# A change to a kernel

A Trainium2 kernel in Tile. Each change is traced through the code before it is run; then its result is given, and at the end why.

## The inputs

From the reference program:

~~~python
D_MODEL = 1024
BATCH = 1
SEQ = 1024
DEPTH = 2
N_MIXERS = 2
HEAD_DIM_A = 64
DIL_GROUPS = ((128, 1), (512, 4), (2048, 16))
HEADS_PER_GROUP_A = 6
N_HEADS_A = HEADS_PER_GROUP_A * len(DIL_GROUPS)
WIDTH_A = N_HEADS_A * HEAD_DIM_A
N_BUCKETS = 32
T5_MAX_DISTANCE = 1024
N_HEADS_B = 16
QK_NOPE_DIM = 64
QK_ROPE_DIM = 32
V_HEAD_DIM = 64
Q_LORA_RANK = 256
KV_LORA_RANK = 128
WIDTH_B = N_HEADS_B * V_HEAD_DIM
IN_B = Q_LORA_RANK + KV_LORA_RANK + QK_ROPE_DIM + WIDTH_B
ROPE_THETA = 10000.0
Q_BLOCK = 128
DEPTH_A = (DEPTH + N_MIXERS - 1) // N_MIXERS
DEPTH_B = DEPTH // N_MIXERS
DEEPNORM_ALPHA = (2.0 * DEPTH) ** 0.25
DEEPNORM_BETA = (8.0 * DEPTH) ** -0.25
LN_EPS = 1e-5
RMS_EPS = 1e-6
NEG_INF = -1e30
kernel_name = "hybrid_dilated_mla_encoder"
_drawn_inputs = setup_inputs
def setup_inputs(seed: int = 0) -> dict:
    key = jax.random.key(seed)
    ks = jax.random.split(key, 20)
    nrm = jax.random.normal
    D = D_MODEL
    x = nrm(ks[0], (BATCH, SEQ, D), jnp.float32)
    c = nrm(ks[1], (BATCH, D), jnp.float32)
    rel_bias = 0.2 * nrm(ks[2], (N_BUCKETS, N_HEADS_A), jnp.float32)
    ada_w = 0.5 * D ** -0.5 * nrm(ks[3], (DEPTH, D, 3 * D), jnp.float32)
    ada_b = 0.02 * nrm(ks[4], (DEPTH, 3 * D), jnp.float32)
    ln_g = 1.0 + 0.05 * nrm(ks[5], (DEPTH, D), jnp.float32)
    ln_b = 0.02 * nrm(ks[6], (DEPTH, D), jnp.float32)
    a_w_in = D ** -0.5 * nrm(ks[7], (DEPTH_A, D, 4 * WIDTH_A), jnp.float32)
    a_w_in = a_w_in.at[:, :, 2 * WIDTH_A:3 * WIDTH_A].multiply(DEEPNORM_BETA)
    a_w_out = DEEPNORM_BETA * WIDTH_A ** -0.5 * nrm(ks[8], (DEPTH_A, WIDTH_A, D), jnp.float32)
    b_w_in = D ** -0.5 * nrm(ks[9], (DEPTH_B, D, IN_B), jnp.float32)
    b_q_norm = 1.0 + 0.05 * nrm(ks[10], (DEPTH_B, Q_LORA_RANK), jnp.float32)
    b_w_uq = Q_LORA_RANK ** -0.5 * nrm(ks[11], (DEPTH_B, Q_LORA_RANK, N_HEADS_B * (QK_NOPE_DIM + QK_ROPE_DIM)), jnp.float32)
    b_kv_norm = 1.0 + 0.05 * nrm(ks[12], (DEPTH_B, KV_LORA_RANK), jnp.float32)
    b_w_ukv = KV_LORA_RANK ** -0.5 * nrm(ks[13], (DEPTH_B, KV_LORA_RANK, N_HEADS_B, QK_NOPE_DIM + V_HEAD_DIM), jnp.float32)
    b_w_ukv = b_w_ukv.at[..., QK_NOPE_DIM:].multiply(DEEPNORM_BETA).reshape(
        DEPTH_B, KV_LORA_RANK, N_HEADS_B * (QK_NOPE_DIM + V_HEAD_DIM))
    b_w_out = DEEPNORM_BETA * WIDTH_B ** -0.5 * nrm(ks[14], (DEPTH_B, WIDTH_B, D), jnp.float32)
    return {"x": x, "c": c, "rel_bias": rel_bias, "ada_w": ada_w, "ada_b": ada_b,
            "ln_g": ln_g, "ln_b": ln_b, "a_w_in": a_w_in, "a_w_out": a_w_out,
            "b_w_in": b_w_in, "b_q_norm": b_q_norm, "b_w_uq": b_w_uq, "b_kv_norm": b_kv_norm,
            "b_w_ukv": b_w_ukv, "b_w_out": b_w_out}
def setup_inputs(seed=0):
    import zlib
    import numpy as np
    out = dict(_drawn_inputs(seed))
    spreads = {}
    factors = {'c': 4.708,
     'rel_bias': 8.0,
     'ada_w': 4.559,
     'ada_b': 8.0,
     'a_w_in': 8.0,
     'a_w_out': 8.0,
     'b_w_in': 5.026,
     'b_q_norm': 8.0,
     'b_w_uq': 8.0,
     'b_kv_norm': 8.0,
     'b_w_ukv': 3.494,
     'b_w_out': 5.159}
    for name, (base, spread) in spreads.items():
        noise = np.random.default_rng([zlib.crc32(name.encode()), seed]).standard_normal(out[name].shape)
        drawn = base * np.exp(spread * noise) if base else spread * noise
        out[name] = __import__('jax').numpy.asarray(drawn.astype(out[name].dtype))
    for name, factor in factors.items():
        out[name] = (out[name] * factor).astype(out[name].dtype)
    return out
~~~

## The kernel

This version passes the check below. Parts that the changes do not touch are left out, as marked.

~~~python
import itertools
import math
import numpy as np
import concourse.bass as bass
import concourse.tile as tile
from concourse import mybir
F32 = mybir.dt.float32
F32R = mybir.dt.float32r
AF = mybir.ActivationFunctionType
ALU = mybir.AluOpType
AX = mybir.AxisListType
PSUM = bass.MemoryType.PSUM
DRAM = bass.MemoryType.DRAM
P = 128
S = 1024
D = 1024
NK = D // P
NPAIR_A = 9
NPAIR_B = 8
ALPHA = math.sqrt(2.0)
NEG = -1e30
MAX_F = 3.0e38
SHARE = (7, 5, 7, 7, 7, 7, 7, 7)
ZEROS = (10, 2, 4, 4)
AHEAD = 1.08
HALVES = (slice(0, 512), slice(512, 1024))
LAST = (slice(0, 512), slice(512, 768), slice(768, 1024))
FIXED = {mybir.EngineType.PE, mybir.EngineType.SP}
ORDERED = FIXED | {mybir.EngineType.Activation, mybir.EngineType.DVE}
def f32(ap):
    return ap.bitcast(F32)
def weave(*gens):
    live = [[g, 0.0, float(total)] for g, total in gens]
    while live:
        it = min(live, key=lambda e: e[1] / e[2])
        try:
            it[1] += next(it[0])
        except StopIteration:
            live.remove(it)
def steps(gen, n):
    for _ in itertools.islice(gen, n):
        yield 1.0
def chain(*gens):
    for g in gens:
        yield from g
class Trunk:
    def __init__(self, nc, tc, A, out):
        self.nc, self.tc, self.A, self.out = nc, tc, A, out
        self.n = 0
        self.bias = {}
    def nm(self, s):
        self.n += 1
        return f"{s}_{self.n}"
    def gt(self, dt=F32, name="g", shape=(P, 1024)):
        return self.G.tile(list(shape), dt, tag="g", name=self.nm(name))
    def ht(self, dt=F32, name="h", shape=(P, 1024)):
        return self.H.tile(list(shape), dt, tag="h", name=self.nm(name))
    def bank(self, name="b"):
        return self.PS.tile([P, 512], F32, tag="b", name=self.nm(name))
    def mm3(self, out, wh, wl, xh, xl, start, stop):
        mm = self.nc.tensor.matmul
        mm(out, wh, xh, start=start, stop=False)
        mm(out, wh, xl, start=False, stop=False)
        mm(out, wl, xh, start=False, stop=stop)
    def w_load(self, src, width=1024):
        t = self.gt(F32, "wraw")
        self.nc.sync.dma_start(t[:, :width], src)
        return t
    def w_split(self, raw, width=1024, lo_engine=None):
        h, l = self.gt(F32R, "wh"), self.gt(F32R, "wl")
        self.nc.scalar.activation(h[:, :width], raw[:, :width], AF.Copy)
        (lo_engine or self.nc.gpsimd).tensor_tensor(l[:, :width], raw[:, :width], f32(h[:, :width]), op=ALU.subtract)
        return h, l
    def run(self):
        nc, tc, A = self.nc, self.tc, self.A
        with tc.tile_pool(name="C", bufs=1) as self.C, tc.tile_pool(name="G", bufs=33) as self.G, tc.tile_pool(
            name="DR", bufs=1, space=DRAM
        ) as self.DR:
            self.PS_cm = tc.tile_pool(name="PS", bufs=8, space=PSUM)
            self.PS = self.PS_cm.__enter__()
            self.PB_cm = tc.tile_pool(name="PB", bufs=1, space=PSUM)
            with tc.tile_pool(name="KP", bufs=1) as self.KP:
# ... lines 83 to 87 left out
            with tc.manual_schedule(engines=FIXED):
                with tc.tile_pool(name="M", bufs=1) as self.M, tc.tile_pool(name="H", bufs=14) as self.H, tc.tile_pool(
                    name="BS", bufs=1
                ) as self.BS:
                    self.layer_a_gate()
                    self.b_in = self.layer_b_in()
                    self.layer_a_out()
                    for _ in self.b_in:
                        pass
                    with tc.manual_schedule(engines=ORDERED):
                        self.layer_b_attention()
                    self.layer_b_out()
                    self.PB_cm.__exit__(None, None, None)
    def consts(self):
        nc, A = self.nc, self.A
        C = self.C
        self.ident = C.tile([P, P], F32, name="ident")
        self.ones = C.tile([P, 1], F32, name="ones")
        nc.gpsimd.memset(self.ones, 1.0)
        self.ones_r = C.tile([P, P], F32R, name="ones_r")
        self.eps = C.tile([P, 2], F32, name="eps")
        nc.gpsimd.memset(self.eps[:, 0:1], 1e-5)
        nc.gpsimd.memset(self.eps[:, 1:2], 1e-6)
        self.sc = C.tile([P, NK], F32, name="sc")
        self.bcol = C.tile([P, NK, 2], F32, name="bcol")
        self.mcol = C.tile([P, NK, 2], F32, name="mcol")
        self.bcol1 = C.tile([P, 4, NK], F32, name="bcol1")
        self.mcol1 = C.tile([P, 2, NK], F32, name="mcol1")
        self.stat = [C.tile([P, 2, 6, 8], F32, name=f"stat{g}") for g in range(3)]
    def startup(self):
        nc, A, KP = self.nc, self.A, self.KP
        sync = nc.sync
        zt = self.gt(F32R, "zeros")
        nc.vector.memset(f32(zt)[:, 0:640], 0.0)
        pz = self.bank("pz")
        def zeros(n):
            for _ in range(n):
                nc.tensor.matmul(pz, zt[:, 0:P], zt[:, P : P + 512], start=True, stop=True)
# ... lines 126 to 128 left out
        def load_ada(dd):
            t = [self.gt(F32, "ada") for _ in range(2)]
            for j in range(2):
                sync.dma_start(t[j], A["ada_ss0"][dd, :, j * 1024 : (j + 1) * 1024])
            return t
        def load_x(dd, parts=(slice(0, 1024),)):
            t = self.gt(F32, "xc")
            for sl in parts:
                sync.dma_start(t[:, sl], A["xt"][dd][:, sl])
            return t
        def load_d(dd):
            adas[dd], xcs[dd] = load_ada(dd), load_x(dd)
# ... lines 141 to 157 left out
        def mod_acc(dd):
            w = [adas[dd][k // 4][:, (k % 4) * 256 : (k % 4) * 256 + 256] for k in range(8)]
            n = SHARE[dd]
            a = KP.tile([P, 256], F32, tag="ot", bufs=3, name=self.nm("acc"))
            nc.vector.tensor_scalar(a, w[0], self.sc[:, 0:1], None, op0=ALU.mult)
            for k in range(1, n):
                nc.vector.scalar_tensor_tensor(a, w[k], self.sc[:, k : k + 1], a, op0=ALU.mult, op1=ALU.add)
            accs[dd] = [(w[k], self.sc[:, k : k + 1]) for k in range(n, 8)] + [(a, self.ones)]
        def mod_sums(dd):
            parts = accs.pop(dd)
            pm = pms[dd] = self.bank("pm")
            for i, (w, x) in enumerate(parts):
                for j in range(2):
                    nc.tensor.matmul(
                        pm[:, j : j + 1], w[:, j * P : j * P + P], x, start=i == j == 0, stop=i == len(parts) - 1,
                        skip_group_check=True,
                    )
                    yield 1.0
        def mod_col(dd):
            pm = pms.pop(dd)
            for j in range(2):
                nc.scalar.activation(
                    self.mcol[:, dd, j : j + 1], pm[:, j : j + 1], AF.Identity, bias=self.bcol[:, dd, j : j + 1]
                )
        def u_hi(dd, sl=slice(0, 1024)):
            if sl.start == 0:
                self.uh[dd], self.ul[dd] = self.gt(F32R, "uh"), self.gt(F32R, "ul")
            x, shift, scale = xcs[dd], self.mcol[:, dd, 0:1], self.mcol[:, dd, 1:2]
            nc.scalar.activation(self.uh[dd][:, sl], x[:, sl], AF.Identity, bias=shift, scale=scale)
            if dd:
                nc.scalar.activation(x[:, sl], x[:, sl], AF.Identity, bias=shift, scale=scale)
            else:
                nc.vector.tensor_scalar(x[:, sl], x[:, sl], scale, shift, op0=ALU.mult, op1=ALU.add)
        def u_lo(dd, sl=slice(0, 1024)):
            nc.vector.tensor_tensor(self.ul[dd][:, sl], xcs[dd][:, sl], f32(self.uh[dd][:, sl]), op=ALU.subtract)
        def all_of(gen):
            for _ in gen:
                pass
        def in_block(dd, blocks=(0, 1, 2)):
# ... lines 197 to 210 left out
            for b, n, w, u, hf in todo:
# ... lines 212 to 217 left out
                yield 1.0
        def split(b):
            whl.append(self.w_split(raws[b], lo_engine=nc.vector))
        zeros(ZEROS[0])
# ... lines 222 to 263 left out
        for b, hf in ((0, 0), (1, 0), (0, 1), (1, 1), (2, 0), (2, 1)):
# ... lines 265 to 268 left out
    def bias_load(self):
        nc, A = self.nc, self.A
        rb = self.KP.tile([33, P], F32, name="rb")
        oh = self.KP.tile([33, 3 * 512], F32, tag="vt", bufs=1, name="oh")
        nc.sync.dma_start(oh, A["onehot"])
        nc.scalar.dma_start(self.sc, A["c"])
        nc.scalar.dma_start(rb, A["rel_bias"])
        self.bias_in = rb, oh
        self.pl = {}
        self.lines = self.KP.tile([96, 512], F32, name="lines")
        self.lines_d = [self.DR.tile([6, 512], F32, name=f"lines_d{g}") for g in range(3)]
    def bias_line(self, g, copy=True):
        rb, oh = self.bias_in
        pl = self.pl[g] = self.bank("pl")
        self.nc.tensor.matmul(pl, rb, oh[:, g * 512 : g * 512 + 512], start=True, stop=True)
        if copy:
            self.bias_copy(g)
    def bias_copy(self, g):
        rows = slice(32 * g, 32 * g + 6)
        self.nc.scalar.copy(self.lines[rows, :], self.pl.pop(g)[rows, :])
    def bias_write(self, g):
        self.nc.gpsimd.dma_start(self.lines_d[g], self.lines[32 * g : 32 * g + 6, :])
    def bias_tile(self, head):
# ... lines 292 to 295 left out
        bt = self.KP.tile([P, 3, 256], F32, tag="bias", bufs=2, name=self.nm("bias"))
# ... lines 297 to 307 left out
    def a_prefetch(self, b):
        if self.a_next <= b and self.a_next < self.A["wa"].shape[0]:
            self.a_queue[self.a_next] = self.w_load(self.A["wa"][self.a_next])
            self.a_next += 1
    def a_dest(self, p):
        g = p // 3
        d = {}
        if g < 2:
            d["qh"], d["ql"] = [self.gt(F32R, "qh") for _ in range(2)], self.gt(F32R, "ql")
            d["k"] = [self.KP.tile([P, 1152], F32R, tag=f"k{e}", bufs=2, name=self.nm("k")) for e in range(2)]
            d["vT"] = self.KP.tile([P, 1152], F32, tag="vT", bufs=1, name=self.nm("vT"))
# ... lines 319 to 322 left out
        else:
            d["q"] = self.gt(F32, "q2")
            d["k"] = self.KP.tile([P, 1152], F32, tag="k0", bufs=2, name=self.nm("k2"))
            d["vT"] = self.KP.tile([P, 1152], F32, tag="vT", bufs=1, name=self.nm("vT2"))
        return d
    def a_view(self, t, g, hf, pad):
        if g == 0:
            return t[:, pad + hf * 512 : pad + hf * 512 + 512]
        if g == 1:
            return t[:, 0:1024].rearrange("p (r j) -> p r j", r=4)[:, :, hf * 128 : hf * 128 + 128]
        return t[:, 0:1024].rearrange("p (i j) -> p i j", i=8)[:, :, hf * 64 : hf * 64 + 64]
    def a_evac(self, kind, p, d, hf, ps):
        nc = self.nc
        g = p // 3
# ... lines 337 to 362 left out
    def a_vtok(self, p, d):
# ... lines 364 to 367 left out
        d["vt"] = self.KP.tile(shape, dt, tag="vt", bufs=1, name=self.nm("vt"))
# ... lines 369 to 383 left out
    def a_proj(self, p):
        d = self.a_dst[p] = self.a_dest(p)
        for kind in "qkv":
            for hf, ps, cost in self.a_block():
                if ps is not None:
                    self.a_evac(kind, p, d, hf, ps)
                yield cost
# ... lines 391 to 397 left out
        for hf in range(2):
# ... lines 399 to 410 left out
    def a_units(self, p):
        g = p // 3
        return 4 if g < 2 else 2
    def zero_padded(self, dt):
        z = [
            [self.KP.tile([P, 256], dt, tag=f"zq{e}{i}", bufs=1, name=self.nm("zq" + "fr"[dt == F32R])) for i in range(2)]
            for e in range(2)
        ]
        for e in range(2):
            for t in z[e]:
                self.nc.gpsimd.memset(f32(t)[64 - 64 * e : 128 - 64 * e, :], 0.0)
        return z
    def a_attn(self, p):
# ... lines 424 to 431 left out
        stage = self.zq
        def staged(i):
            e, up = i // 4, i % 4
            own = slice(64 * e, 64 * e + 64)
            src = (d["ql"] if g < 2 else d["q"])[own, up * 256 : up * 256 + 256]
            nc.gpsimd.tensor_copy(stage[e][i % 2][own, :], f32(src) if g < 2 else src)
        def front(i):
# ... lines 439 to 444 left out
            sb = self.KP.tile([P, 512], F32, tag="sb", bufs=3, name=self.nm("sb"))
# ... lines 446 to 473 left out
        def middle(i):
# ... lines 475 to 479 left out
            if g == 2:
                h = self.KP.tile([P, 256], F32, tag="ot", bufs=3, name=self.nm("pt2"))
# ... lines 482 to 495 left out
        def back(i):
# ... lines 497 to 526 left out
            if up % 2 == 1:
# ... lines 528 to 540 left out
                else:
                    tmp = self.KP.tile([P, 512], F32, tag="ot", bufs=3, name=self.nm("ot"))
                    nc.scalar.copy(tmp[mine, :], po[other, :])
                    nc.vector.tensor_tensor(dst, src(po[mine, :]), src(tmp[mine, :]), op=ALU.add)
        cost = self.a_cost[g]
# ... lines 546 to 565 left out
    def layer_a_attention(self):
        nc = self.nc
        self.o = {}
        self.rows_d = self.DR.tile([2, 1, 1024], F32, name="rows_d")
        nc.vector.tensor_copy(self.ones_r, self.ones.to_broadcast([P, P]))
        self.pt0 = []
        for i in range(2):
            self.pt0.append([self.KP.tile([P, 1024], F32R, name=f"pt0{x}{i}") for x in "hl"])
# ... lines 574 to 589 left out
    def a_early_gates(self, n):
        for b in range(n):
            t = self.early[b] = self.gt(F32, "graw")
            for hf, ps, cost in self.a_block():
                if ps is not None:
                    self.nc.scalar.copy(t[:, hf * 512 : hf * 512 + 512], ps)
                yield cost
    def merge_lines(self):
        nc = self.nc
        X, Y = self.ht(F32, "X"), self.ht(F32, "Y")
        part = lambda t, i, n=1: t[0:48, i * P : (i + n) * P]
        stat_d = self.DR.tile([2, 2, 48, P], F32, name="stat_d")
        self.f_d = self.DR.tile([3, 6, 1024], F32, name="f_d")
# ... lines 603 to 624 left out
        V = nc.vector
        def got(s, g):
            t = part(X, 3 * s + g)
            return t if g == 0 else t.rearrange("p (r j) -> p j r", j=32 if g == 1 else 16)
        def put(i, g):
            t = part(Y, i)
            return t if g == 0 else t.rearrange("p (j r) -> p j r", j=32 if g == 1 else 16)
# ... lines 632 to 638 left out
        V.tensor_tensor(part(Y, 3), part(Y, 3), part(Y, 4), op=ALU.add)
        V.tensor_tensor(part(Y, 3), part(Y, 3), part(Y, 5), op=ALU.add)
# ... lines 641 to 645 left out
    def factors(self, b):
        t = self.fs[b] = self.ht(F32, "f")
        for e in range(2):
            h = 2 * (b % 3) + e
            self.nc.sync.dma_start(t[64 * e : 64 * e + 64, :], self.f_d[b // 3, h : h + 1, :].to_broadcast([64, 1024]))
    def y_block(self, b):
        nc = self.nc
        if b + 2 < NPAIR_A:
            self.factors(b + 2)
        o = self.o[b]
        nc.vector.tensor_tensor(o, o, self.fs.pop(b), op=ALU.mult)
        nc.gpsimd.tensor_tensor(o, o, self.gs.pop(b), op=ALU.mult)
    def ada_rows(self, rows, acc, slots, h, l, bank, row_tile):
        nc, A = self.nc, self.A
        jobs = [(r, hf, k) for r in rows for hf in range(2) for k in range(8)]
        def load(s):
            if s < len(jobs):
                r, hf, k = jobs[s]
                nc.sync.dma_start(slots[s % 3], A["ada_row"][r, k, :, hf * 512 : hf * 512 + 512])
        load(0)
        load(1)
        for s, (r, hf, k) in enumerate(jobs):
# ... lines 668 to 697 left out
    def ada_first(self):
        t = [self.KP.tile([P, 1152], F32, tag="k1", bufs=2, name=self.nm("ada")) for _ in range(2)]
        slots = [t[0][:, 512:1024], t[1][:, 0:512], t[1][:, 512:1024]]
        h, l = self.pt0[0][0][:, 0:512], self.pt0[0][1][:, 0:512]
        row = lambda: self.KP.tile([P, 512], F32, tag="ot", bufs=3, name=self.nm("row"))
        return self.ada_rows(range(3), t[0][:, 0:512], slots, h, l, self.bank, row)
    def ada_last(self):
        t = [self.gt(F32, "ada") for _ in range(3)]
        hl = self.gt(F32R, "adhl")
        slots = [t[1][:, 0:512], t[1][:, 512:1024], t[2][:, 0:512]]
        return self.ada_rows(
            (3,), t[0][:, 0:512], slots, hl[:, 0:512], hl[:, 512:1024], self.mbank, lambda: t[0][:, 512:1024]
        )
    def ada_row(self, r):
        t = self.ht(F32, "row")
        self.nc.sync.dma_start(t, self.rows_d[r].to_broadcast([P, 1024]))
        return t
    def ln_row(self, i):
        t = self.ht(F32, "lnrow")
        self.nc.sync.dma_start(t, self.A["ln"][i : i + 1, :].to_broadcast([P, 1024]))
        return t
    def layer_a_gate(self):
        nc, A = self.nc, self.A
# ... lines 721 to 736 left out
    def layer_a_out(self):
        nc, A = self.nc, self.A
        n = NPAIR_A
        self.u1, self.active, self.waiting, self.pumped = {}, [], [], 0
        self.xn_d = self.DR.tile([8, P, 1024], F32, name="xn_d")
        raws, hl, yts, xr = {}, {}, {}, {}
        self.modulation_cols()
        def fetch(w):
            if w < 2 * n:
                raws[w] = self.w_load(A["wo_a"][w % n])
        def prep(w):
            sw, b = divmod(w, n)
            hl[w] = self.w_split(raws.pop(w), lo_engine=nc.vector if sw else nc.gpsimd)
            yt = yts[w] = self.gt(F32R, "yt")
            src = self.o[b][:, sw * 512 : sw * 512 + 512]
            nc.scalar.activation(yt[:, 0:512], src, AF.Copy)
            nc.vector.tensor_tensor(yt[:, 512:1024], src, f32(yt[:, 0:512]), op=ALU.subtract)
        def residual(t):
            xr[t] = self.gt(F32, "xr")
            nc.sync.dma_start(xr[t], A["x"][t * P : t * P + P, :])
        def product(w, i):
            h, l = hl[w]
            yt = yts[w]
            ts = slice(i * P, i * P + P)
            tl = slice(512 + i * P, 512 + i * P + P)
            for hf in range(2):
                ns = slice(hf * 512, hf * 512 + 512)
                self.mm3(ps[i][hf], yt[:, ts], yt[:, tl], h[:, ns], l[:, ns], w % n == 0, w % n == n - 1)
        def gated(i, t):
            z = self.gt(F32, "z")
            for hf in range(2):
                ns = slice(hf * 512, hf * 512 + 512)
                nc.vector.tensor_tensor(z[:, ns], ps[i][hf], gate[:, ns], op=ALU.mult)
            self.waiting.append(self.a_norm(t, z, xr.pop(t)))
        fetch(0)
        fetch(1)
        prep(0)
        gate = self.ada_row(0)
        ps = self.a_banks()
# ... lines 776 to 785 left out
        ps = self.a_banks()
# ... lines 787 to 812 left out
    def a_banks(self):
        return [[self.bank("po") for _ in range(2)] for _ in range(4)]
    def modulation_cols(self):
        V = self.nc.vector
        sh, sc = self.mcol1[:, 0, :], self.mcol1[:, 1, :]
        g, b = self.bcol1[:, 2, :], self.bcol1[:, 3, :]
        V.tensor_scalar(sc, sc, 1.0, None, op0=ALU.add)
        V.tensor_tensor(b, b, sc, op=ALU.mult)
        V.tensor_tensor(sh, b, sh, op=ALU.add)
        V.tensor_tensor(sc, g, sc, op=ALU.mult)
    def pump(self, n=1):
        for _ in range(n):
            self.pumped += 1
            if self.waiting and self.pumped % 2 == 1:
                self.active.append(self.waiting.pop(0))
            for g in list(self.active):
                if next(g, None) is None:
                    self.active.remove(g)
    def norm_stages(self, z, other, a, eps):
        nc = self.nc
        mv = self.M.tile([P, 6], F32, tag="mv", bufs=5, name=self.nm("mv"))
# ... lines 834 to 844 left out
    def a_norm(self, i, z, xr):
        nc = self.nc
        yield from self.norm_stages(z, xr, ALPHA, self.eps[:, 0:1])
        nc.gpsimd.dma_start(self.xn_d[i], z)
        self.u1[i] = z
    def b_lat_weights(self, j):
        if j == 0:
            self.wl = []
        nc = self.nc
        raw = self.ht(F32, "wlraw")
        nc.sync.dma_start(raw[:, 0:832], self.A["wlat"][:, j * 832 : j * 832 + 832])
        h, l = self.ht(F32R, "wlh"), self.ht(F32R, "wll")
        nc.scalar.activation(h[:, 0:832], raw[:, 0:832], AF.Copy)
        nc.gpsimd.tensor_tensor(l[:, 0:832], raw[:, 0:832], f32(h[:, 0:832]), op=ALU.subtract)
        self.wl.append((h, l))
    def layer_b_in(self):
        nc, A = self.nc, self.A
        wl = self.wl
        nb = self.M.tile([P, 512], F32, tag="rden", bufs=2, name="normb")[:, 0:384]
        nc.sync.dma_start(nb, A["bnorm"].to_broadcast([P, 384]))
        nc.vector.tensor_scalar(nb[:, 0:256], nb[:, 0:256], 96.0**-0.5, None, op0=ALU.mult)
        ktab = self.M.tile([P, 512], F32, tag="rden", bufs=2, name="ktab")
        ktab = ktab[:, 0:256].rearrange("p (i a c) -> p i a c", i=8, a=2)
        nc.sync.dma_start(ktab, A["ktab"])
        U = [[(self.gt(F32R, "u1h"), self.gt(F32R, "u1l")) for _ in range(2)] for _ in range(4)]
        self.lat = [(self.gt(F32R, "lath"), self.gt(F32R, "latl")) for _ in range(3)]
        self.kb = [[self.ht(F32R, "kb") for _ in range(2)] for _ in range(2)]
        self.kr = self.M.tile([P, 512], F32R, name="kr")
# ... lines 873 to 892 left out
        def latents(i):
# ... lines 894 to 900 left out
            ss = self.M.tile([P, 4], F32, tag="ss", bufs=2, name=self.nm("ss"))
            tmp = self.M.tile([P, 64], F32, tag="krt", bufs=1, name=self.nm("krt"))
# ... lines 903 to 921 left out
        def latents_t(i):
# ... lines 923 to 927 left out
            for h, l, rows, j in dst:
                src = pt[rows, j * P : j * P + P]
                nc.scalar.copy(h, src)
                nc.vector.tensor_tensor(l, src, f32(h), op=ALU.subtract)
            sl = slice((i % 4) * P, (i % 4) * P + P)
            for rows in ((slice(0, P),) if i < 4 else (slice(32, 64), slice(96, 128))):
                nc.scalar.copy(self.kr[rows, sl], pt[rows, 3 * P : 4 * P])
            nc.vector.tensor_tensor(
                self.kb[0][1][64:96, c : c + P], pt[32:64, 3 * P : 4 * P], f32(self.kr[32:64, sl]), op=ALU.subtract
            )
        transposes(0, (0, 1))
# ... lines 939 to 954 left out
        latents_t(6)
        self.wu, self.wv, self.q, self.gT, self.rope_d = {}, {}, {}, [], {}
        def gate(b, hf, bank):
            if hf == 0:
                self.gT.append(self.gt(F32, "gT"))
            h, l = ready[b]
            ps = bank("pg")
            for kb in range(NK):
                ks = slice(kb * P, kb * P + P)
                uh, ul = (t[:, (kb % 2) * 512 : (kb % 2) * 512 + 512] for t in U[kb // 2][hf])
                self.mm3(ps, h[:, ks], l[:, ks], uh, ul, kb == 0, kb == NK - 1)
                if 2 <= b <= 4 and kb % 2:
                    next(gate1, None)
                yield 648.0
            nc.scalar.activation(self.gT[b][:, hf * 512 : hf * 512 + 512], ps, AF.Silu)
        gate1 = None
        for b in range(8):
            if b + 2 < 8:
                gq[b + 2] = self.bw_load(b + 2)
            first = gate(b, 0, self.bank if b < 2 else self.mbank)
            if b < 7:
                for _ in first:
                    pass
            else:
                weave((first, 5184.0), (self.b_turn_first(), 2600.0))
            if b == 0:
                latents_t(7)
            if b + 1 < 8:
                ready[b + 1] = self.bw_split(gq.pop(b + 1))
            if b < 6:
                for _ in gate(b, 1, self.bank if b < 2 else self.mbank):
                    pass
            if b == 1:
                self.PS_cm.__exit__(None, None, None)
                self.PB = self.PB_cm.__enter__()
            if b == 0:
                self.kb.append([self.ht(F32R, "kb") for _ in range(2)])
                self.b_rope_rows()
            if b == 1:
                gate1 = self.ada_last()
            if b == 2:
                self.wuraw = {}
                self.b_wload(0)
                self.b_weights(0)
                self.b_tab()
        for _ in gate1:
            pass
        weave((chain(gate(6, 1, self.mbank), gate(7, 1, self.mbank)), 10368.0), (self.b_qk_first(), 4500.0))
    def bw_load(self, b):
        t = self.ht(F32, "wgraw")
        self.nc.sync.dma_start(t, self.A["wg_b"][b])
        return t
    def bw_split(self, raw):
        h, l = self.ht(F32R, "wgh"), self.ht(F32R, "wgl")
        self.nc.scalar.activation(h, raw, AF.Copy)
        self.nc.gpsimd.tensor_tensor(l, raw, f32(h), op=ALU.subtract)
        return h, l
    def b_wload(self, p):
        if p >= NPAIR_B:
            return
        A, BS = self.A, self.BS
        raw = BS.tile([P, 640], F32, tag="wuraw", bufs=1, name=self.nm("wuraw"))
        n = 384 if p % 2 else 640
        self.nc.sync.dma_start(raw[:, 0:n], A["wu_o" if p % 2 else "wu_e"][p // 2])
        rv = None
        if p % 2 == 0:
            rv = BS.tile([P, 256], F32, tag="wvraw", bufs=1, name=self.nm("wvraw"))
            self.nc.sync.dma_start(rv, A["wv"][p // 2])
        self.wuraw[p] = raw, rv, n
    def b_weights(self, p):
        nc, BS = self.nc, self.BS
        raw, rv, n = self.wuraw.pop(p)
        h = BS.tile([P, 640], F32R, tag="wuh", bufs=1, name=self.nm("wuh"))
        l = BS.tile([P, 640], F32R, tag="wul", bufs=1, name=self.nm("wul"))
        nc.scalar.activation(h[:, 0:n], raw[:, 0:n], AF.Copy)
        nc.gpsimd.tensor_tensor(l[:, 0:n], raw[:, 0:n], f32(h[:, 0:n]), op=ALU.subtract)
        self.wu[p] = (h, l)
        if rv is not None:
            h = BS.tile([P, 256], F32R, tag="wvh", bufs=1, name=self.nm("wvh"))
            l = BS.tile([P, 256], F32R, tag="wvl", bufs=1, name=self.nm("wvl"))
            nc.scalar.activation(h, rv, AF.Copy)
            nc.gpsimd.tensor_tensor(l, rv, f32(h), op=ALU.subtract)
            self.wv[p // 2] = (h, l)
        self.b_wload(p + 1)
    def b_v(self, quad, j):
        nc = self.nc
        h, l = self.wv[quad]
        if j == 0:
            self.vq[quad] = []
        elif j == 3:
            self.wv.pop(quad)
        ch, cl = self.lat[2]
        ps = self.mbank()
        for n in range(2):
            ts = slice((2 * j + n) * P, (2 * j + n) * P + P)
            self.mm3(ps[:, n * 256 : n * 256 + 256], ch[:, ts], cl[:, ts], h, l, True, True)
        def split():
            t = self.gt(F32R, "vq")
            self.vq[quad].append(t)
            t = t.rearrange("p (a q c) -> p a q c", a=4, c=64)
            src = ps.rearrange("p (a e c) -> p a e c", a=4, e=2)
            hi, lo = t[:, :, 0:4:3, :], t[:, :, 1:3, :]
            nc.scalar.copy(hi, src)
            nc.vector.tensor_tensor(lo, src, f32(hi), op=ALU.subtract)
        return split
    def b_rope_rows(self):
        dma, first = self.nc.gpsimd.dma_start, self.kb[0][1]
        for j in range(2):
            dma(first[96:128, j * 512 : j * 512 + 512], self.kr[32 * j : 32 * j + 32, :])
        for n in (1, 2):
            dma(self.kb[n][1][64:128, :], first[64:128, :])
    def b_product(self, w, c, sl):
        h, l = w
        ps = self.mbank()
        for kb in range(2):
            ws = slice(c + kb * P, c + kb * P + P)
            self.mm3(ps, h[:, ws], l[:, ws], self.lat[kb][0][:, sl], self.lat[kb][1][:, sl], kb == 0, kb == 1)
        return ps
    def b_tab(self):
        self.cs = self.ht(F32, "cs")
        self.nc.sync.dma_start(self.cs, self.A["qtab"])
    def b_rope_store(self, rd, ab, sl, engine):
        nc = self.nc
        hl = self.ht(F32R, "rope")
        nc.scalar.activation(hl[:, 0:512], ab[:, 0:512], AF.Copy)
        engine.tensor_tensor(hl[:, 512:1024], ab[:, 0:512], f32(hl[:, 0:512]), op=ALU.subtract)
        for a in range(2):
            for x in range(2):
                nc.sync.dma_start(rd[:, x, a, :, sl], f32(hl[64 * a : 64 * a + 64, x * 512 : x * 512 + 512]))
    def b_rope_rows_d(self, p):
        rd = self.rope_d[p] = self.rope_d[p + 1] = self.DR.tile([4, 2, 2, 16, 1024], F32, name=f"rope_d{p}")
        return rd
    def b_turn_first(self):
        V = self.nc.vector
        rd = self.b_rope_rows_d(0)
        for hf in range(2):
            sl = slice(hf * 512, hf * 512 + 512)
            ps = self.b_product(self.wu[0], 384, sl)
            yield 1300.0
            ab = self.ht(F32, "ab")
            cos, sin = self.cs[0:64, sl], self.cs[64:128, sl]
            for a in range(2):
                x, y = slice(64 * a, 64 * a + 64), slice(64 - 64 * a, 128 - 64 * a)
                V.tensor_tensor(ab[x, 0:512], ps[x, :], cos, op=ALU.mult)
                V.tensor_tensor(ab[y, 512:1024], ps[x, :], sin, op=ALU.mult)
            yield 0.0
            for rows, op in ((slice(0, 64), ALU.subtract), (slice(64, 128), ALU.add)):
                V.tensor_tensor(ab[rows, 0:512], ab[rows, 0:512], ab[rows, 512:1024], op=op)
            yield 0.0
            self.b_rope_store(rd, ab, sl, V)
    def b_tabs(self):
        self.tabs = [self.gt(F32, "tab") for _ in range(2)]
        for i, t in enumerate(self.tabs):
            for a in range(2):
                self.nc.sync.dma_start(t[64 * a : 64 * a + 64, :], self.A["qtab"][64 * i : 64 * i + 64, :])
    def b_turn(self, p, hf):
        nc = self.nc
        if hf == 0:
            self.b_rope_rows_d(p)
        sl = slice(hf * 512, hf * 512 + 512)
        ps = self.b_product(self.wu[p], 384, sl)
        ab = []
        def turn():
            t = self.ht(F32, "ab")
            for i in range(2):
                nc.vector.tensor_tensor(t[:, i * 512 : i * 512 + 512], ps, self.tabs[i][:, sl], op=ALU.mult)
            if hf:
                self.tabs = None
            w = self.ht(F32, "absw")
            for a in range(2):
                nc.sync.dma_start(w[64 * a : 64 * a + 64, 0:512], t[64 - 64 * a : 128 - 64 * a, 512:1024])
            for rows, op in ((slice(0, 64), ALU.subtract), (slice(64, 128), ALU.add)):
                nc.gpsimd.tensor_tensor(t[rows, 0:512], t[rows, 0:512], w[rows, 0:512], op=op)
            ab.append(t)
        def store():
            self.b_rope_store(self.rope_d[p], ab.pop(), sl, nc.gpsimd)
        return turn, store
    def b_heads(self, p):
        self.heads = [(self.gt(F32R, "q"), self.gt(F32R, "q"), self.kb[(2 * p + e) % 3]) for e in range(2)]
    def b_rotary(self, p):
        nc = self.nc
        third = (self.ht if p else self.gt)(F32R, "q3")
        rd = self.rope_d.pop(p)
        for e, (qa, qb, k) in enumerate(self.heads):
            rows = rd[2 * (p % 2) + e]
            nc.sync.dma_start(f32(qb[64:128, :]), rows.rearrange("x a c t -> (x a c) t"))
            q3 = third[:, e * 512 : e * 512 + 512]
            for g in range(4):
                src = rows[0].rearrange("a c (i z t) -> (a c) i z t", z=2, t=P)[:, :, g // 2, :]
                nc.sync.dma_start(f32(q3[32 * g : 32 * g + 32, :]).rearrange("p (i t) -> p i t", t=P), src)
            self.q[2 * p + e] = (qa, qb, q3)
    def b_qk(self, p, kind, hf):
        nc = self.nc
        w = h, l = self.wu[p]
        sl = slice(hf * 512, hf * 512 + 512)
        heads = self.heads
        up, down = slice(0, 64), slice(64, 128)
        if kind == "q":
            ps = self.b_product(w, 0, sl)
            places = [(((qa, up), (qb, up)), ((qa, down),)) for qa, qb, k in heads]
        else:
            ps = self.mbank()
            ch, cl = self.lat[2]
            self.mm3(ps, h[:, 256:384], l[:, 256:384], ch[:, sl], cl[:, sl], True, True)
            places = [(((k[0], up), (k[0], down)), ((k[1], up),)) for qa, qb, k in heads]
        def staged():
            hl = self.ht(F32R, "hl")
            nc.scalar.copy(hl[:, 0:512], ps)
            nc.vector.tensor_tensor(hl[:, 512:1024], ps, f32(hl[:, 0:512]), op=ALU.subtract)
            for x in range(2):
                for e in range(2):
                    src = f32(hl[64 * e : 64 * e + 64, x * 512 : x * 512 + 512])
                    for t, rows in places[e][x]:
                        nc.sync.dma_start(f32(t[rows, sl]), src)
        def direct():
            for e in range(2):
                src = ps[64 * e : 64 * e + 64, :]
                for t, rows in places[e][0]:
                    nc.scalar.copy(t[rows, sl], src)
            for e in range(2):
                (t, rows), = places[e][1]
                h, hr = places[e][0][0]
                nc.vector.tensor_tensor(t[rows, sl], ps[64 * e : 64 * e + 64, :], f32(h[hr, sl]), op=ALU.subtract)
        return staged if p else direct
    def b_qk_first(self):
        self.b_heads(0)
        self.b_rotary(0)
        for hf in range(2):
            for kind, cost in (("q", 1300.0), ("k", 650.0)):
                split = self.b_qk(0, kind, hf)
                yield cost
                split()
                yield 0.0
    def mbank(self, name="m"):
        return self.PB.tile([P, 512], F32, tag="t", bufs=4, name=self.nm(name))
    def layer_b_attention(self):
        nc = self.nc
        st, dens, rden = {}, {}, {}
        den_d = self.DR.tile([32, 512], F32, name="den_d")
        def full(w, a):
            hd, t = w // 4, 2 * (w % 4)
            (qa, qb, q3), k = self.q[hd], self.kb[hd % 3]
            ts = slice((t + a) * P, (t + a) * P + P)
            for n, (q, kk) in enumerate(((qa, k[0]), (qb, k[1]))):
                for j in range(2):
                    ks = slice(j * 512, j * 512 + 512)
                    nc.tensor.matmul(sc[w][a][:, ks], q[:, ts], kk[:, ks], start=n == a == 0, stop=n == a == 1)
            if a and w % 4 == 3:
                self.q.pop(hd)
        def small(w):
            hd, t = w // 4, w % 4
            q3 = self.q[hd][2]
            for g in range(4):
                rows = slice(32 * g, 32 * g + 32)
                ks = slice((g % 2) * 512, (g % 2) * 512 + 512)
                nc.tensor.matmul(
                    sc[w][g // 2][:, ks], q3[rows, t * P : t * P + P], self.kr[rows, :],
                    start=g >= 2, stop=g < 2, tile_position=(32 * g, 0),
                )
        def maximum(w, a):
            m = mx[w, a] = self.M.tile([P, 4], F32, tag="mb", bufs=4, name=self.nm("mb"))
            nc.vector.tensor_reduce(m[:, 0:1], sc[w][a], axis=AX.X, op=ALU.max, negate=True)
        def expo(w, a):
            hd, t = w // 4, 2 * (w % 4) + a
            if t == 0:
                dens[hd] = self.M.tile([P, 8], F32, tag="den", bufs=3, name=self.nm("den"))
            pr = prs[w, a] = self.ht(F32, "pr")
            nc.scalar.activation(
                pr, sc[w][a], AF.Exp, bias=mx.pop((w, a))[:, 0:1], accum_out=dens[hd][:, t : t + 1]
            )
            if a:
                sc.pop(w)
        def reciprocal(w):
            d = dens[w // 4][:, 2 * (w % 4) - 2 : 2 * (w % 4) + 2]
            nc.vector.reciprocal(d, d)
        def turned(w, a):
            pr = prs.pop((w, a))
            tb[w, a] = []
            for j in range(2):
                t = self.mbank("t")
                for c in range(4):
                    kt = 4 * j + c
                    nc.tensor.transpose(t[:, c * P : c * P + P], pr[:, kt * P : kt * P + P], self.ident)
                tb[w, a].append(t)
        def part(w, a, j, x):
            return pts[w][j][x].rearrange("p (k q) -> p k q", k=4)[:, :, a * P : a * P + P]
        def high(w, a):
            if a == 0:
                pts[w] = [(self.gt(F32R, "pth"), self.gt(F32R, "ptl")) for _ in range(2)]
            for j in range(2):
                nc.scalar.copy(part(w, a, j, 0), tb[w, a][j].rearrange("p (k q) -> p k q", k=4))
        def low(w, a):
            for j, t in enumerate(tb.pop((w, a))):
                src = t.rearrange("p (k q) -> p k q", k=4)
                nc.vector.tensor_tensor(part(w, a, j, 1), src, f32(part(w, a, j, 0)), op=ALU.subtract)
# ... lines 1250 to 1262 left out
        def spread(v, bank):
            hd = v // 2
            t = rden[v] = self.M.tile([P, 512], F32, tag="rden", bufs=2, name=self.nm("rden"))
            mine, other = slice(64 * (hd % 2), 64 * (hd % 2) + 64), 64 - 64 * (hd % 2)
            rows = t[other : other + 4, 0:P]
            nc.scalar.copy(rows, bank[0:4, 256:384])
            nc.sync.dma_start(den_d[v].rearrange("(a b) -> a b", b=P), rows)
            nc.sync.dma_start(t[mine, :], den_d[v : v + 1, :].to_broadcast([64, 512]))
        def output(w):
            hd, t0 = w // 4, (w % 4) * 256
            e, po = hd % 2, ob.pop(w)
            mine, other = slice(64 * e, 64 * e + 64), slice(64 - 64 * e, 128 - 64 * e)
            g = self.gT[hd // 2][mine, t0 : t0 + 256]
            w3 = self.ht(F32, "osum")
            nc.scalar.copy(w3[mine, 0:256], po[other, 0:256])
            if w % 2:
                spread(w // 2, po)
            nc.vector.tensor_tensor(w3[mine, 256:512], po[mine, 0:256], w3[mine, 0:256], op=ALU.add)
            nc.gpsimd.tensor_tensor(g, w3[mine, 256:512], g, op=ALU.mult)
        def normalise(v):
            hd = v // 2
            mine = slice(64 * (hd % 2), 64 * (hd % 2) + 64)
            g = self.gT[hd // 2][mine, v % 2 * 512 : v % 2 * 512 + 512]
            nc.gpsimd.tensor_tensor(g, g, rden.pop(v)[mine, :], op=ALU.mult)
# ... lines 1287 to 1290 left out
        for w in range(nw + 2):
            p, r = divmod(w, 8)
            now, old = w < nw, 1 <= w <= nw
            more = p + 1 < NPAIR_B
            if now:
                sc[w] = [self.PB.tile([P, 1024], F32, tag="s", bufs=2, name=self.nm("s")) for _ in range(2)]
# ... lines 1297 to 1309 left out
                full(w, 1)
                maximum(w, 1)
            if old:
                turned(w - 1, 1)
                high(w - 1, 1)
                low(w - 1, 1)
            splits = []
            if p % 2 == 0 and now and r < 2:
                splits += [self.b_v(p // 2, j) for j in (range(4) if w == 0 else () if w == 1 else (2 * r, 2 * r + 1))]
            if more and r == 3:
                self.b_heads(p + 1)
            if more and 3 <= r <= 6:
                splits.append(self.b_qk(p + 1, "kqkq"[r - 3], (r - 3) // 2))
            if more and p % 2 and r in (0, 2):
                turn, store = self.b_turn(p + 1, r // 2)
                splits.append(turn)
                rot.append((w + 1, store))
            late = splits.pop() if w >= 8 and r == 1 and p % 2 == 0 and splits else None
            for f in splits[:2]:
                f()
            if now:
                expo(w, 1)
            for f in splits[2:]:
                f()
            if more and r == 6:
                self.b_rotary(p + 1)
            if w >= 2:
                values(w - 2)
                output(w - 2)
            if late:
                late()
            while rot and rot[0][0] <= w:
                rot.pop(0)[1]()
            if w == 0:
                self.b_weights(1)
            if r == 7 and p + 2 < NPAIR_B:
                self.b_weights(p + 2)
                if p % 2 == 0:
                    self.b_tabs()
            if p == 7:
                if r < 4:
                    self.b_wo_load(r)
                if 1 <= r <= 4:
                    self.b_wo_split(r - 1, nc.gpsimd)
                if r >= 5:
# ... lines 1355 to 1362 left out
            if w == nw + 1:
                self.b_out_blocks(1, range(4))
            if w >= 5 and w % 2:
                normalise((w - 5) // 2)
        self.b_last = lambda: normalise(31)
    def b_wo_load(self, b):
        raw = self.woraw[b] = self.ht(F32, "woraw")
        self.nc.sync.dma_start(raw, self.A["wo_b"][b])
    def b_wo_split(self, b, lo_engine):
        self.wo[b] = self.w_split(self.woraw.pop(b), lo_engine=lo_engine)
    def b_yt(self, b, hf):
        nc = self.nc
        src = self.gT[b][:, hf * 512 : hf * 512 + 512]
        y = self.yt[b, hf] = self.gt(F32R, "ytb")
        nc.scalar.activation(y[:, 0:512], src, AF.Copy)
        nc.vector.tensor_tensor(y[:, 512:1024], src, f32(y[:, 0:512]), op=ALU.subtract)
    def b_out_blocks(self, i, blocks, pieces=HALVES):
        if i not in self.po:
            if i < 7:
                self.po[i] = self.PB.tile([P, 1024], F32, tag="s", bufs=2, name=self.nm("po"))
            else:
                self.po[i] = [self.mbank("po") for _ in LAST]
        ts = slice((i % 4) * P, (i % 4) * P + P)
        tl = slice(512 + ts.start, 512 + ts.stop)
# ... lines 1387 to 1392 left out
    def b_rows(self):
        self.row_gate = self.ada_row(1)
        self.row_g = self.ln_row(0)
        self.xs = {0: self.b_x(0)}
    def b_x(self, i):
        t = self.ht(F32, "x1")
        self.nc.sync.dma_start(t, self.xn_d[i])
        return t
    def layer_b_out(self):
# ... lines 1402 to 1405 left out
        gate, rg, xs = self.row_gate, self.row_g, self.xs
# ... lines 1407 to 1409 left out
        def x1(i):
            if i not in xs:
                xs[i] = self.b_x(i)
            t = xs[i]
            nc.gpsimd.tensor_tensor(t, t, rg, op=ALU.mult)
            nc.gpsimd.tensor_tensor(t, t, rb, op=ALU.add)
        def finish(i):
            z, x = self.ht(F32, "zb"), xs.pop(i)
            mv = self.M.tile([P, 6], F32, tag="mv", bufs=5, name=self.nm("mv"))
# ... lines 1419 to 1428 left out
        def last(i):
            z, w = self.ht(F32, "zb"), self.ht(F32, "xnb")
            mv = self.M.tile([P, 12], F32, name="mvl")
            c, mean = mv[:, 3:4], mv[:, 4:5]
            x = xs.pop(i)
            def square(n, ns):
                nc.scalar.activation(x[:, ns], z[:, ns], AF.Square, bias=c, accum_out=mv[:, n : n + 1])
# ... lines 1436 to 1484 left out
        for _ in active:
            pass
        for _ in end:
# ... lines 1488 to 1503 left out
def _arrays(inputs):
    c = np.ascontiguousarray
    I = {k: np.asarray(v) for k, v in inputs.items()}
# ... lines 1507 to 1547 left out
def kernel(**inputs):
    import concourse.bacc as bacc
    from concourse.bass_utils import run_bass_kernel_spmd
    nc = bacc.Bacc("TRN2", target_bir_lowering=False, num_devices=1)
    arrays = _arrays(inputs)
    A = {k: nc.dram_tensor(k, v.shape, mybir.dt.from_np(v.dtype), kind="ExternalInput").ap() for k, v in arrays.items()}
    out = nc.dram_tensor("out", (S, D), F32, kind="ExternalOutput").ap()
    with tile.TileContext(nc, schedule_with_timeline_sim=True) as tc:
        Trunk(nc, tc, A, out).run()
    r = run_bass_kernel_spmd(nc, [arrays], core_ids=[0])
    return r.results[0]["out"].reshape(1, S, D)
~~~

## The check

Each version is built for the chip and then run in the instruction-level simulator with its race detector on. The run must end, and the outputs must be finite and agree with the reference within bounds. A version can fail by a data race, a semaphore race, a deadlock, NaN or inf, wrong values, a read of memory that it has not written, or a refusal by the build. The simulator fills memory that was never written with NaN and refuses most reads of bytes that still belong to an earlier tile. Tile gives a tile its slot at its first write; tiles of one tag take their slots in the order in which the code first writes them, while other ready work may be reordered; a deadlock over slots is found when the kernel is built. The race detector takes semaphore waits and drains, with what follows from them, as order. Queue order serves between TensorE's matmuls and transposes, except in the row-tile case below; on another engine it does not order a compute instruction's write after an earlier compute instruction's read, whatever the distance. It also counts as data races, when nothing orders them, two engines on one PSUM bank and 32-partition quadrant, reads included; two matmuls from different row tiles of one tiling mode into one bank and quadrant; and two Pool instructions in which different Q7 cores both read or both write the same 16 partitions, the cores being counted from each operand's start partition. A wait on an engine's compute instruction covers its earlier compute instructions. Most reads of SBUF or PSUM bytes last written under another tensor's name are refused, padding included.

## Change 1, to the kernel above

~~~diff
--- before.py
+++ after.py
@@ -96,7 +96,7 @@
                         pass
                     with tc.manual_schedule(engines=ORDERED):
                         self.layer_b_attention()
-                    self.layer_b_out()
+                        self.layer_b_out()
                     self.PB_cm.__exit__(None, None, None)
     def consts(self):
         nc, A = self.nc, self.A
@@ -972,7 +972,7 @@
             if b + 2 < 8:
                 gq[b + 2] = self.bw_load(b + 2)
             first = gate(b, 0, self.bank if b < 2 else self.mbank)
-            if b < 7:
+            if b != 6:
                 for _ in first:
                     pass
             else:
@@ -993,13 +993,14 @@
             if b == 1:
                 gate1 = self.ada_last()
             if b == 2:
-                self.wuraw = {}
+                self.wuraw, self.wvraw = {}, {}
                 self.b_wload(0)
                 self.b_weights(0)
+                self.b_vweights(0)
                 self.b_tab()
         for _ in gate1:
             pass
-        weave((chain(gate(6, 1, self.mbank), gate(7, 1, self.mbank)), 10368.0), (self.b_qk_first(), 4500.0))
+        weave((chain(gate(6, 1, self.mbank), gate(7, 1, self.mbank)), 10368.0), (self.b_qk_first(), 4000.0))
     def bw_load(self, b):
         t = self.ht(F32, "wgraw")
         self.nc.sync.dma_start(t, self.A["wg_b"][b])
@@ -1030,12 +1031,16 @@
         nc.gpsimd.tensor_tensor(l[:, 0:n], raw[:, 0:n], f32(h[:, 0:n]), op=ALU.subtract)
         self.wu[p] = (h, l)
         if rv is not None:
-            h = BS.tile([P, 256], F32R, tag="wvh", bufs=1, name=self.nm("wvh"))
-            l = BS.tile([P, 256], F32R, tag="wvl", bufs=1, name=self.nm("wvl"))
-            nc.scalar.activation(h, rv, AF.Copy)
-            nc.gpsimd.tensor_tensor(l, rv, f32(h), op=ALU.subtract)
-            self.wv[p // 2] = (h, l)
+            self.wvraw[p // 2] = rv
         self.b_wload(p + 1)
+    def b_vweights(self, quad):
+        nc, BS = self.nc, self.BS
+        rv = self.wvraw.pop(quad)
+        h = BS.tile([P, 256], F32R, tag="wvh", bufs=1, name=self.nm("wvh"))
+        l = BS.tile([P, 256], F32R, tag="wvl", bufs=1, name=self.nm("wvl"))
+        nc.scalar.activation(h, rv, AF.Copy)
+        nc.gpsimd.tensor_tensor(l, rv, f32(h), op=ALU.subtract)
+        self.wv[quad] = (h, l)
     def b_v(self, quad, j):
         nc = self.nc
         h, l = self.wv[quad]
@@ -1102,11 +1107,14 @@
                 V.tensor_tensor(ab[rows, 0:512], ab[rows, 0:512], ab[rows, 512:1024], op=op)
             yield 0.0
             self.b_rope_store(rd, ab, sl, V)
-    def b_tabs(self):
-        self.tabs = [self.gt(F32, "tab") for _ in range(2)]
-        for i, t in enumerate(self.tabs):
+    def b_tabs(self, hf):
+        t = self.tabs[hf] = self.gt(F32, "tab")
+        for i in range(2):
             for a in range(2):
-                self.nc.sync.dma_start(t[64 * a : 64 * a + 64, :], self.A["qtab"][64 * i : 64 * i + 64, :])
+                self.nc.sync.dma_start(
+                    t[64 * a : 64 * a + 64, i * 512 : i * 512 + 512],
+                    self.A["qtab"][64 * i : 64 * i + 64, hf * 512 : hf * 512 + 512],
+                )
     def b_turn(self, p, hf):
         nc = self.nc
         if hf == 0:
@@ -1115,12 +1123,11 @@
         ps = self.b_product(self.wu[p], 384, sl)
         ab = []
         def turn():
-            t = self.ht(F32, "ab")
+            t, tab = self.ht(F32, "ab"), self.tabs.pop(hf)
             for i in range(2):
-                nc.vector.tensor_tensor(t[:, i * 512 : i * 512 + 512], ps, self.tabs[i][:, sl], op=ALU.mult)
-            if hf:
-                self.tabs = None
-            w = self.ht(F32, "absw")
+                part = slice(i * 512, i * 512 + 512)
+                nc.vector.tensor_tensor(t[:, part], ps, tab[:, part], op=ALU.mult)
+            w = self.gt(F32, "absw")
             for a in range(2):
                 nc.sync.dma_start(w[64 * a : 64 * a + 64, 0:512], t[64 - 64 * a : 128 - 64 * a, 512:1024])
             for rows, op in ((slice(0, 64), ALU.subtract), (slice(64, 128), ALU.add)):
@@ -1175,16 +1182,15 @@
                 (t, rows), = places[e][1]
                 h, hr = places[e][0][0]
                 nc.vector.tensor_tensor(t[rows, sl], ps[64 * e : 64 * e + 64, :], f32(h[hr, sl]), op=ALU.subtract)
-        return staged if p else direct
+        return staged if p or (kind, hf) == ("q", 1) else direct
     def b_qk_first(self):
         self.b_heads(0)
         self.b_rotary(0)
-        for hf in range(2):
-            for kind, cost in (("q", 1300.0), ("k", 650.0)):
-                split = self.b_qk(0, kind, hf)
-                yield cost
-                split()
-                yield 0.0
+        for kind, hf, cost in (("k", 0, 650.0), ("k", 1, 650.0), ("q", 0, 1300.0)):
+            split = self.b_qk(0, kind, hf)
+            yield cost
+            split()
+            yield 0.0
     def mbank(self, name="m"):
         return self.PB.tile([P, 512], F32, tag="t", bufs=4, name=self.nm(name))
     def layer_b_attention(self):
@@ -1313,15 +1319,22 @@
                 turned(w - 1, 1)
                 high(w - 1, 1)
                 low(w - 1, 1)
+            if r == 7 and p % 2 == 0 and p + 2 < NPAIR_B:
+                self.tabs = {}
+                self.b_tabs(0)
+            if r == 0 and p % 2 and more:
+                self.b_tabs(1)
             splits = []
             if p % 2 == 0 and now and r < 2:
                 splits += [self.b_v(p // 2, j) for j in (range(4) if w == 0 else () if w == 1 else (2 * r, 2 * r + 1))]
+            if w == 1:
+                splits.append(self.b_qk(0, "q", 1))
             if more and r == 3:
                 self.b_heads(p + 1)
             if more and 3 <= r <= 6:
                 splits.append(self.b_qk(p + 1, "kqkq"[r - 3], (r - 3) // 2))
-            if more and p % 2 and r in (0, 2):
-                turn, store = self.b_turn(p + 1, r // 2)
+            if more and p % 2 and r in (1, 2):
+                turn, store = self.b_turn(p + 1, r - 1)
                 splits.append(turn)
                 rot.append((w + 1, store))
             late = splits.pop() if w >= 8 and r == 1 and p % 2 == 0 and splits else None
@@ -1340,12 +1353,12 @@
                 late()
             while rot and rot[0][0] <= w:
                 rot.pop(0)[1]()
-            if w == 0:
+            if w == 1:
                 self.b_weights(1)
             if r == 7 and p + 2 < NPAIR_B:
                 self.b_weights(p + 2)
-                if p % 2 == 0:
-                    self.b_tabs()
+            if r == 5 and p % 2 and more:
+                self.b_vweights((p + 1) // 2)
             if p == 7:
                 if r < 4:
                     self.b_wo_load(r)
~~~

### Trace

1. Hunks, in order.
- `run`: `layer_b_out()` moves inside `manual_schedule(engines=ORDERED)`, so ACT and DVE keep code order there too.
- `layer_b_in`: `b_turn_first` is woven with gate(6,0) instead of gate(7,0); it touches H tiles `ab` and `rope`, PB tag `t`, and `rope_d[0]`.
- b == 2: dictionary `wvraw` and a call `b_vweights(0)`. The weave total becomes 4000.
- `b_weights` / `b_vweights`: the `wvh`/`wvl` split is made separately; BS tags have bufs=1.
- `b_tabs(hf)`: one G tile per half instead of one per cos/sin table.
- `b_turn`: tab popped per half; `absw` moves from H (14 slots) to G (33 slots).
- `b_qk` / `b_qk_first`: order k0, k1, q0; q half 1 becomes `staged` and goes to w == 1.
- Attention loop: tabs at r=7 and r=0, turns at r=1 and 2, `b_weights(1)` at w == 1, `b_vweights` at r == 5 of odd p.

2. Deferred q half. Are columns 512:1024 of head 0's q read before they are written? `full` reads `ts = slice((t + a) * P, ...)` with `t = 2 * (w % 4)`: w=0 takes columns 0:256, w=1 takes 256:512, w=2 takes 512:768. `sc[w]` is created in trip w, so the unprinted `full(w, 0)` cannot run a trip earlier. Trip 1 appends `self.b_qk(0, "q", 1)` and `for f in splits[:2]` runs it. The staged DMAs write hi to (qa, up) and (qb, up), and lo to (qa, down), for both e. The rows qb[64:128] come from `b_rotary(0)` over all 1024 columns. K is complete in both halves before w=0. Every byte has a writer first.

3. Are `self.heads` and `wu[0]` still those of pair 0 at w=1? `b_heads(1)` comes at r == 3. `b_weights(1)` rewrites the single `wuh`/`wul` slot, and it now sits under `if w == 1`, later in the body than the `b_qk` call. Product first, overwrite second. `wu[1]` is next needed at w=3 by `b_qk(1, "k", 0)`, so the late load is still in time. `staged` adds one H tile at w=1, where kb holds 5 and the pr, osum and hl tiles are few: below 14.

4. V weights with bufs=1. b=2: `b_weights(0)` stores rv in `wvraw[0]`, `b_wload(1)` is odd and makes no wvraw, `b_vweights(0)` pops quad 0. w=1: `b_wload(2)` writes the wvraw slot; the quad 0 readers were emitted before. w=7: `b_weights(2)` records `wvraw[1]`. w=13 (p=1, r=5): `b_vweights(1)` pops it and writes wvh; the last readers of `wv[0]` were at w=0. w=15: `b_weights(3)` calls `b_wload(4)`, overwriting raw after its readers at w=13. w=16 and 17 read `wv[1]`. Middle: recorded w=23, split w=29, raw overwritten w=31. Last: recorded w=39, split w=45, used w=48 and 49. At p=7 `more` is false. No missing key and no slot cycle.

5. Tables. Does the new layout give the same numbers? Old: `tabs[i][64a.., sl]` = qtab rows 64i, columns of half hf. New: `t[64a.., i*512..]` = qtab rows 64i, columns hf*512. Same values, all 1024 columns written. Made at w=7 (hf 0) and w=8 (hf 1); popped at w=9 and w=10 by `b_turn(p + 1, r - 1)`. For p=6, `p + 2 < NPAIR_B` is false and p=7 has no `more`, so the last tables are those of w=39 and 40.

6. Stores: `rot.append((w + 1, store))` gives a store at w=10 for the turn of w=9, and at w=11 for that of w=10. `b_rotary(2)` is at w=14 and reads the DRAM rows afterwards. `wu[2]` was written at w=7 and stays until w=15. At r=1 with odd p, `late` is None because `p % 2 == 0` fails, so the turn goes through `splits[:2]`.

7. G count, the tight place, since ORDERED engines cannot hoist a release. Held: gT 8, lat 6, vq 4. At w=7 after `full(7, 1)`: q of pair 1 is 4, pts[5] and pts[6] are 8, tab 1: 31. At w=8: 18 + 4 + 8 + 2 tabs = 32. At w=9, before `values(7)`: 32, and `absw` makes 33 even if tab 0 is counted; its last DVE read precedes the absw write, so 32 really. At w=10: one tab, absw, 32 or fewer. At w=17 no tab is live, and the `late` split still waits for `values(15)`. It fits in 33.

8. H count. The turns now stand on neighbouring trips, so two `ab` tiles overlap at w=10: kb 6, q3 1, pr(10,0) 1, ab 2 = 10, then pr(10,1) 11, osum 12, rope 13. At w=11, ab 1 and hl 1 replace two ab. Under 14, helped by absw leaving.

9. PB tag `t`, 4 banks. w=1: the turned banks are released by `high` and `low` before the product; one product bank is added. w=9 has one product bank where r=0 had it. No more than before at any r.

10. Turn at b == 6. `wu[0]` and `cs` are made at b=2. H: kb 3 written by then, cs 1, `ready[6]` 2, wgraw 1 = 7; ab, rope twice = 11. Then wgh/wgl of block 7 make 13, and the readers of ab and rope (DVE, ACT, SP stores) are all emitted before and need nothing later. PE's gate(7,0) then waits for that split; no cycle. `b_rotary(0)` comes later than both stores. G during `b_qk_first`: the half 0 U tiles (8) are free after gate(7,0): 8 + 8 + 6 + 5 = 27.

11. `layer_b_out` in order. Could an ACT or DVE write wait for a slot that a later instruction on the same engine releases? Its bodies are largely left out, as is part of `b_out_blocks`. The printed parts (`x1`, `xs.pop(i)`, `zb`, the two `s` tiles, three `mbank` tiles for i=7) show no such inversion. Data dependencies always follow code order, so only slots could bite. For G: wo 16, yt half 0 8, gT 8 = 32; one yt of half 1 makes 33, and its own two reads free a gT. Order does not hurt there as far as printed. `PB_cm.__exit__` still comes after.

12. Legality: `absw` is f32 [128,1024] in SBUF, read by Pool with the same `rows` as `t`, so cores and partitions agree. The staged DMAs are f32 to f32 through the `f32()` views, no cast; a cast is what the Trainium skill's DMA page restricts to the GpSimd queue. `tab` is SBUF and `ps` PSUM, so the DVE instruction has one PSUM tensor input, the limit that the Trainium skill's PSUM page gives.

13. Weighing: no printed fault. The riskiest new access is `full(2, ·)` reading q columns 512:768, closed by `if w == 1: splits.append(self.b_qk(0, "q", 1))` ahead of `b_weights(1)`. The remaining exposure is a slot deadlock in the partly unprinted `layer_b_out`. The forecast is a pass.

Verdict before the run: it passes the check (chance of passing: 84 in 100).

### Result

The version passed the check.

## Why change 1 passed

A near version deadlocked:

~~~text
DeadlockException: Deadlock detected!
Tile wuraw_981_6779 (needed by I-6780, InstDMACopy from kernel.py::1019) is waiting for a slot of tag 'wuraw' of pool 'BS' (bufs=1); all of that tag's slots are held by wuraw_918_6293.
Tile wuh_979_6775 (needed by I-6777, InstActivation from kernel.py::1030) is waiting for a slot of tag 'wuh' of pool 'BS' (bufs=1); all of that tag's slots are held by wuh_916_6289.
Tile m_996_6835 (needed by I-6836, InstMatmult from kernel.py::62) is waiting for a slot of tag 't' of pool 'PB' (bufs=4); all of that tag's slots are held by t_985_6793, t_986_6798, t_994_6821, t_995_6826.
[cut]
~~~

From that version to this one:

~~~diff
--- before.py
+++ after.py
@@ -1183,5 +1183,5 @@
                 h, hr = places[e][0][0]
                 nc.vector.tensor_tensor(t[rows, sl], ps[64 * e : 64 * e + 64, :], f32(h[hr, sl]), op=ALU.subtract)
-        return staged if p else direct
+        return staged if p or (kind, hf) == ("q", 1) else direct
     def b_qk_first(self):
         self.b_heads(0)
@@ -1354,5 +1354,5 @@
             while rot and rot[0][0] <= w:
                 rot.pop(0)[1]()
-            if w == 0:
+            if w == 1:
                 self.b_weights(1)
             if r == 7 and p + 2 < NPAIR_B:
~~~

The easiest place to break was the single `wuh`/`wul` slot. The product of `self.b_qk(0, "q", 1)` moved into trip 1 of the attention loop and reads `self.wu[0]`. `if w == 1: self.b_weights(1)` stands later in that trip, so the old weights get their last read before a successor asks for the slot.

The near version kept `if w == 0`. There `wuh_979` waits for `wuh_916`, likely `wu[1]` behind `wu[0]`. The message names the waiting instruction, `InstActivation`. ACT is in `ORDERED`, so the later `high` copies stay behind it. PE has already filled four `t` banks, likely those of `turned(0, 0)` and `turned(0, 1)`, which only `high` and `low` free. The matmul on `m_996`, likely the deferred q product since `b_v` makes none at w == 1, gets no bank, so `wuh_916` is never released. `wuraw_981` waits behind `wuraw_918`, whose reader is that same blocked split.

The rule comes from the task's statement and the code: a slot is given at first write, and order is fixed on ACT and PE. The move to w == 1 breaks this cycle. The switch from `direct` to `staged` requests no `wuh` slot; its own effect was not run.

On a chip. No chip run of this version is shown, and a pass in the simulator leaves that open.

The trace in hindsight. The forecast was right. Step 3 decided it: "Product first, overwrite second". Step 9 is false in "No more than before at any r": r = 1 formerly had no product bank at w=1 or in odd p, and now has one at w=1 and in p = 1, 3 and 5. Its bank total also omits `values`, which is left out. The slot counts of steps 7 and 8 and the G count of step 10 recount as written (32 at w=8, 27 later). Step 11 rests on left-out lines of `layer_b_out` and `b_out_blocks`; the pass settles its doubt over a slot deadlock, and the bank doubt of step 9. Step 3 did not spell out the ACT-to-PE cycle that the earlier placement would make.

To carry over. When a product is deferred past its old place, check that the call that first writes the next tile of its operand's bufs=1 tag still comes after it in code. Under a fixed engine order, an earlier request can block the very copies that free the product's PSUM bank.
